# A change to a kernel

A Trainium2 kernel in Tile for eight cores. Each change is traced through the code before it is run; then its result is given, and at the end why.

## The inputs

From the reference program:

~~~python
D_MODEL = 2048
BATCH = 1
SEQ = 256
DEPTH = 1
GRID_W = 64
CTX_LEN = 256
N_HEADS_ATTN = 16
HEAD_DIM = 64
D_ATTN = N_HEADS_ATTN * HEAD_DIM
D_MIX = D_MODEL
D_CONV = D_MIX - D_ATTN
N_CONV_GROUPS = 16
CONV_WIDTH = 3
WIN_H = 8
WIN_W = 16
ROW_BLOCK = 2
D_FF = 5632
ROPE_BASE = 10000.0
EPS = 1e-6
N_MOD = 9
SPLITS = (D_ATTN, 2 * D_ATTN, 3 * D_ATTN, 3 * D_ATTN + D_CONV, 3 * D_ATTN + 2 * D_CONV)
D_IN = 3 * D_ATTN + 3 * D_CONV
kernel_name = "hybrid_na_shortconv_macaron_dit_layer"
_drawn_inputs = setup_float32
def setup_float32(seed: int = 0) -> dict:
    key = jax.random.key(0)
    ks = jax.random.split(key, 24)
    f32 = jnp.float32
    L, D = DEPTH, D_MODEL
    def nrm(k, shape, s):
        return jax.random.normal(k, shape, f32) * s
    def gain(k, shape):
        return 1.0 + 0.05 * jax.random.normal(k, shape, f32)
    return {
        "x": nrm(ks[0], (BATCH, SEQ, D), 1.0),
        "c": nrm(ks[1], (BATCH, D), 1.0),
        "ctx": nrm(ks[2], (BATCH, CTX_LEN, D), 1.0),
        "c_ctx": nrm(ks[3], (D,), 1.0),
        "w_ada": nrm(ks[4], (L, D, N_MOD * D), 0.5 * D ** -0.5),
        "b_ada": nrm(ks[5], (L, N_MOD * D), 0.02),
        "ff1_norm": gain(ks[6], (L, D)),
        "ff1_w_in": nrm(ks[7], (L, D, 2 * D_FF), D ** -0.5),
        "ff1_w_out": nrm(ks[8], (L, D_FF, D), D_FF ** -0.5),
        "mix_norm": gain(ks[9], (L, D)),
        "w_in": nrm(ks[10], (L, D, D_IN), D ** -0.5),
        "q_norm": gain(ks[11], (L, HEAD_DIM)),
        "k_norm": gain(ks[12], (L, HEAD_DIM)),
        "rpb": nrm(ks[13], (L, N_HEADS_ATTN, 2 * WIN_H - 1, 2 * WIN_W - 1), 0.1),
        "conv_w": nrm(ks[14], (L, CONV_WIDTH, D_CONV), CONV_WIDTH ** -0.5),
        "conv_b": nrm(ks[15], (L, D_CONV), 0.02),
        "out_norm_attn": gain(ks[16], (L, D_ATTN)),
        "out_norm_conv": gain(ks[17], (L, D_CONV)),
        "w_out": nrm(ks[18], (L, D_MIX, D), D_MIX ** -0.5),
        "ff2_norm": gain(ks[19], (L, D)),
        "ff2_w_in": nrm(ks[20], (L, D, 2 * D_FF), D ** -0.5),
        "ff2_w_out": nrm(ks[21], (L, D_FF, D), D_FF ** -0.5),
    }
def setup_float32(seed=0):
    import zlib
    import numpy as np
    out = dict(_drawn_inputs(seed))
    spreads = {}
    factors = {'ff1_norm': 7.116,
     'mix_norm': 2.911,
     'q_norm': 8.0,
     'k_norm': 8.0,
     'rpb': 40.716,
     'conv_b': 64.0,
     'out_norm_attn': 25.79,
     'out_norm_conv': 25.75,
     'ff2_norm': 8.0}
    for name, (base, spread) in spreads.items():
        noise = np.random.default_rng([zlib.crc32(name.encode()), seed]).standard_normal(out[name].shape)
        drawn = base * np.exp(spread * noise) if base else spread * noise
        out[name] = __import__('jax').numpy.asarray(drawn.astype(out[name].dtype))
    for name, factor in factors.items():
        out[name] = (out[name] * factor).astype(out[name].dtype)
    return out
def setup_inputs():
    return {k: jnp.asarray(v).astype(jnp.bfloat16) for k, v in setup_float32(0).items()}
~~~

## The kernel

This version passes the check below. Parts that the changes do not touch are left out, as marked.

~~~python
import numpy as np
import ml_dtypes
import concourse.bass as bass
import concourse.tile as tile
from concourse import mybir
BF = mybir.dt.bfloat16
F32 = mybir.dt.float32
F16 = mybir.dt.float16
HS = 2.0 ** -6
ALU = mybir.AluOpType
ACT = mybir.ActivationFunctionType
AX = mybir.AxisListType
GROUPS = [list(range(8))]
D = 2048
EPS = 1e-6
_ALL = ("core_a", "core_b", "hbm")
def input_shard_spec():
    return {
        "ff1_norm": (None, _ALL),
        "mix_norm": (None, _ALL),
        "ff2_norm": (None, _ALL),
        "rpb": (None, _ALL, None, None),
        "conv_w": (None, None, _ALL),
        "conv_b": (None, _ALL),
        "out_norm_attn": (None, _ALL),
        "out_norm_conv": (None, _ALL),
        "ff1_w_out": (None, _ALL, None),
    }
def _tables():
# ... lines 30 to 34 left out
    sn = np.concatenate([-np.sin(ar), np.sin(ar), -np.sin(ac), np.sin(ac)], 1)
    rope = np.stack([cs, sn], 0).astype(np.float32)
    rope = rope.reshape(2, 2, 128, 64).transpose(2, 0, 1, 3)
    qc = np.arange(64)
    st = np.clip(qc - 8, 0, 48)
# ... lines 40 to 42 left out
    mask = np.tile(m, (2, 4))[::-1]
    return np.ascontiguousarray(rope), np.ascontiguousarray(mask)
def kernel(tc, ins, outs):
    nc = tc.nc
    rope_np, mask_np = _tables()
    bf = ml_dtypes.bfloat16
    eye = np.eye(128, dtype=np.float32)
    consts = nc.inline_tensor(np.concatenate([eye, eye[::-1], mask_np], 1).astype(bf), name="cst_bf")
    eyef = nc.inline_tensor(eye, name="cst_eyef")
    ropet = nc.inline_tensor(rope_np.reshape(128, 256), name="cst_rope")
    SYNC = mybir.DependencyInfo(mybir.DependencyClass.Sync, mybir.DependencyReason.DATA)
    pid = nc.sync.partition_id()
    ET = mybir.EngineType
    with (
        tc.sbuf_pool(name="cst", bufs=1) as cp,
        tc.sbuf_pool(name="wts", bufs=1) as wp,
        tc.sbuf_pool(name="act", bufs=1) as ap,
        tc.psum_pool(name="ps", bufs=8) as pp,
        tc.manual_schedule(engines={ET.PE, ET.SP}),
    ):
        def T(shape, dt=F32, name=None, tag=None, pool=ap, **kw):
            return pool.tile(shape, dt, name=name, tag=tag or name, **kw)
        def PS(shape, dt=F32, name="bank"):
            return pp.tile(shape, dt, name=name, tag="bank")
        hist = []
        def bulk(out, in_, depth=3):
            i = nc.sync.dma_start(out=out, in_=in_)
            if len(hist) >= depth:
                tc.add_manual_dep(i.ins, hist[-depth].ins.name, SYNC, reason="throttle")
            hist.append(i)
            return i
        cs_raw = T([128, 2, 16], BF, "cs_raw")
        nc.scalar.dma_start(out=cs_raw[:, 0, :], in_=ins["c"][0].rearrange("(p k) -> p k", k=16))
        nc.scalar.dma_start(out=cs_raw[:, 1, :], in_=ins["c_ctx"].rearrange("(p k) -> p k", k=16))
        xt = [T([128, 2048], BF, f"xt{i}", tag=f"tok{i}") for i in range(2)]
        for i in range(2):
            nc.scalar.dma_start(out=xt[i][:], in_=ins["x"][0, i * 128:(i + 1) * 128, :])
        cbf = T([128, 512], BF, "cbf", pool=cp)
        nc.scalar.dma_start(out=cbf[:], in_=consts[:, :])
        ident = cbf[:, 0:128]
        anti = cbf[:, 128:256]
        eyf = T([128, 128], F32, "eyf", pool=cp)
        nc.scalar.dma_start(out=eyf[:], in_=eyef[:, :])
        mask = cbf[:, 256:512]
        par = T([32, 128], BF, "par", pool=cp)
        rows = [("ff1_norm", 0, 2), ("mix_norm", 2, 2), ("ff2_norm", 4, 2), ("out_norm_attn", 6, 1), ("out_norm_conv", 7, 1), ("conv_b", 11, 1)]
        for nm, r0, n in rows:
            nc.scalar.dma_start(out=par[r0:r0 + n, :], in_=ins[nm][0].rearrange("(r q) -> r q", q=128))
        nc.scalar.dma_start(out=par[8:11, :], in_=ins["conv_w"][0])
        bav = ins["b_ada"][0].rearrange("(j c q) -> j c q", c=16, q=128)
        wada = ins["w_ada"][0].rearrange("(p k) c -> p k c", k=16)
        ada_sb = {}
        ADA_SLOT = {1: "wq0", 0: "wq1", 2: "wm0", 4: "wm1", 3: "wm2", 5: "ada", 7: "wm0", 6: "wm1", 8: "wm2"}
        def load_ada(j):
            t = wp.tile([128, 16, 256], BF, name=f"ada{j}", tag=ADA_SLOT[j])
            for hf in range(2):
                bulk(t[:, hf * 8:(hf + 1) * 8, :], wada[:, hf * 8:(hf + 1) * 8, bass.ds(pid * 256 + j * 2048, 256)])
            ada_sb[j] = t
        load_ada(1)
        load_ada(0)
        for j in range(9):
            nc.sync.dma_start(out=par[12 + 2 * j:14 + 2 * j, :], in_=bav[j, bass.ds(pid * 2, 2), :])
        w1v = ins["ff1_w_in"][0].rearrange("(k p) (s c) -> p k s c", p=128, s=2)
        w2v = ins["ff2_w_in"][0].rearrange("(k p) (s c) -> p k s c", p=128, s=2)
        def load_ffin(v, nm):
            ts = []
            for k in range(16):
                t = wp.tile([128, 2, 704], BF, name=f"{nm}{k}", tag=f"ffin{k}")
                bulk(t[:], v[:, k, :, bass.ds(pid * 704, 704)])
                ts.append(t)
            return ts
        w1 = load_ffin(w1v, "w1_")
        xs = T([128, 2, 256], BF, "xs")
        csd = T([128, 2, 256], BF, "csd")
        nc.sync.dma_start(out=xs[:], in_=ins["x"][0].rearrange("(t p) c -> p t c", p=128)[:, :, bass.ds(pid * 256, 256)])
        nc.sync.dma_start(out=csd[:], in_=ins["ctx"][0].rearrange("(t p) c -> p t c", p=128)[:, :, bass.ds(pid * 256, 256)])
        ct = [T([128, 2048], BF, f"ct{i}", tag=f"tok{i}") for i in range(2)]
        for i in range(2):
            bulk(ct[i][:], ins["ctx"][0, i * 128:(i + 1) * 128, :])
        w1o = [wp.tile([128, 2, 2048], BF, name=f"w1o{i}", tag=f"wq{i}") for i in range(3)]
        for k in range(6):
            n = 128 if k < 5 else 64
            bulk(w1o[k // 2][:n, k % 2, :], ins["ff1_w_out"][0, k * 128:k * 128 + n, :])
        load_ada(2)
        load_ada(4)
        load_ada(3)
        wmix = [wp.tile([128, 16, 2, 128], BF, name=f"wmix{i}", tag=f"wm{i}") for i in range(3)]
        wmv = ins["w_in"][0].rearrange("(k p) (s c) -> p k s c", p=128, s=6)
        for i in range(3):
            for k in range(0, 16, 4):
                for s in range(2):
                    bulk(wmix[i][:, k:k + 4, s, :], wmv[:, k:k + 4, 2 * i + s, bass.ds(pid * 128, 128)])
        wo = wp.tile([128, 16, 256], BF, name="wo", tag="wo")
        wov = ins["w_out"][0].rearrange("(k p) c -> p k c", p=128)
        ones = T([128, 128], BF, "ones", pool=cp)
        nc.vector.memset(ones[:], 1.0)
        onesf = T([128, 128], F32, "onesf", pool=cp)
        nc.vector.memset(onesf[:], 1.0)
        ident16 = T([128, 128], F16, "ident16", pool=cp)
        nc.vector.tensor_copy(ident16[:], ident)
        csv = T([128, 16, 2], F16, "csv", pool=cp)
        for v in range(2):
            nc.scalar.activation(csv[:, :, v], cs_raw[:, v, :], ACT.Silu)
        I32 = mybir.dt.int32
        def rsqrt(dst, src, scale, bias, shape, nm):
            x = T(shape, F32, f"rqx{nm}")
            y = T(shape, F32, f"rqy{nm}")
            t = T(shape, F32, f"rqt{nm}")
            nc.vector.tensor_scalar(x[:], src, scale, bias, ALU.mult, ALU.add)
            nc.vector.tensor_scalar(t[:].bitcast(I32), x[:].bitcast(I32), 1, None, ALU.logical_shift_right)
            nc.vector.tensor_scalar(y[:].bitcast(I32), t[:].bitcast(I32), -1, 0x5F3759DF, ALU.mult, ALU.add)
            for it in range(3):
                nc.vector.tensor_tensor(t[:], y[:], y[:], ALU.mult)
                nc.vector.scalar_tensor_tensor(t[:], t[:], -0.5, x[:], ALU.mult, ALU.mult)
                nc.vector.scalar_tensor_tensor(dst if it == 2 else y[:], t[:], 1.5, y[:], ALU.add, ALU.mult)
        def norm_T(tiles, nm):
            xT = T([128, 16, 256], F16, f"{nm}nT", tag=f"{nm}nT")
            for i, t in enumerate(tiles):
                ss = T([128, 1], F32, f"{nm}ss{i}")
                junk = T([128, 2048], BF, f"junk{nm}{i}", tag="snd0")
                nc.scalar.activation(junk[:], t[:], ACT.Square, accum_out=ss[:])
                rs = T([128, 1], F32, f"{nm}rs{i}")
                rsqrt(rs[:], ss[:], 1.0 / D, EPS, [128, 1], f"{nm}{i}")
                t16 = t[:].bitcast(F16)
                nc.vector.tensor_scalar(t16, t[:], rs[:], None, ALU.mult)
                for g in range(2):
                    ps = PS([128, 8, 128], F16)
                    for k in range(8):
                        kk = g * 8 + k
                        nc.tensor.transpose(ps[:, k, :], t16[:, kk * 128:(kk + 1) * 128], ident16[:])
                    (nc.vector.tensor_copy if g else nc.scalar.copy)(xT[:, g * 8:(g + 1) * 8, i * 128:(i + 1) * 128], ps[:])
            return xT
        xnT = norm_T(xt, "x")
        pps = PS([128, 32], BF)
        nc.tensor.transpose(pps[:, :30], par[:30, :], ident[:30, :30])
        pt = T([128, 32], F32, "pt", pool=cp)
        nc.vector.tensor_copy(pt[:, :30], pps[:, :30])
        pb1 = T([128, 18], F32, "pb1", pool=cp)
        nc.vector.tensor_scalar(pb1[:], pt[:, 12:30], 1.0, None, ALU.add)
        def ada_mm(j):
            ps = PS([128, 2, 2], F32)
            for h in range(2):
                for k in range(16):
                    nc.tensor.matmul(ps[:, h, :], lhsT=ada_sb[j][:, k, h * 128:(h + 1) * 128], rhs=csv[:, k, :], start=(k == 0), stop=(k == 15))
            return ps
        def bias2(j, b=None):
            src = pt[:, 12 + 2 * j:14 + 2 * j] if b is None else b[:, 2 * j:2 * j + 2]
            return src.unsqueeze(2).to_broadcast([128, 2, 2])
        def ada_scale(j, grow, dst, mul=1.0):
            ps = ada_mm(j)
            t = T([128, 2, 2], F32, f"adat{j}")
            nc.vector.tensor_tensor(t[:], ps[:], bias2(j, pb1), ALU.add)
            g = pt[:, grow:grow + 2].unsqueeze(2).to_broadcast([128, 2, 2])
            if mul != 1.0:
                nc.vector.scalar_tensor_tensor(dst, t[:], float(mul), g, ALU.mult, ALU.mult)
            else:
                nc.vector.tensor_tensor(dst, t[:], g, ALU.mult)
        def ada_shift(j, dst):
            ps = ada_mm(j)
            nc.vector.tensor_tensor(dst, ps[:], bias2(j), ALU.add)
        def ada_gate(j, dst, mul):
            ps = ada_mm(j)
            nc.vector.tensor_tensor(dst, ps[:], bias2(j), ALU.add)
            if mul != 1.0:
                nc.vector.tensor_scalar(dst, dst, mul, None, ALU.mult)
        def ag(out, in_, pat, stream=None, extra=()):
            pairs = [(out, in_, pat)] + list(extra)
            with tc.collective(replica_groups=GROUPS, shared_outs=[o for o, _, _ in pairs], sems=1, stream=stream) as cc:
                (recv,) = cc.sems
                n = 0
                for o, i, p in pairs:
                    n += cc.remote_dma_broadcast_einops(o, i, remote_sem=recv, repeat=p, sizes={"a": 4, "p": 16} if "(a p)" in p else None)
                cc.wait_inc(recv, n, acquire=[o for o, _, _ in pairs])
        def a2a(out, in_, stream=None):
            with tc.collective(replica_groups=GROUPS, shared_outs=[out], sems=1, stream=stream) as cc:
                (recv,) = cc.sems
                n = cc.remote_dma_broadcast_einops(out, in_, remote_sem=recv, rearrange="R p S f -> S p R f")
                cc.wait_inc(recv, n, acquire=[out])
        m1s = T([128, 2, 4], F32, "m1s")
        m1 = T([128, 8, 2, 4], F32, "m1")
        ada_scale(1, 0, m1s[:, :, 0:2])
        ada_shift(0, m1s[:, :, 2:4])
        ag(m1[:].rearrange("p r h c -> p r (h c)"), m1s[:].rearrange("p h c -> p (h c)"), "R p f -> S p R f")
        def modulate_k(dst, src, mods, k, v):
            nc.vector.tensor_scalar(dst, src, mods[:, k // 2, k % 2, v:v + 1], mods[:, k // 2, k % 2, 2 + v:3 + v], ALU.mult, ALU.add)
        def lhs_in(w, k, f):
            c = f * 128 if f < 5 else (768 + (f - 5) * 128 if f < 10 else 640)
            return w[k][:].rearrange("p s c -> p (s c)")[:, c:c + 128]
        hx = xnT
        hidx = T([128, 6, 256], F16, "hidx")
        hidc = T([128, 6, 256], F16, "hidc")
        def silu_to(src, n, nm, p=128):
            t = T([128, n], F32, nm, tag={"s5x": "s50", "s5c": "s51"}.get(nm, nm))
            nc.scalar.activation(t[:p], src, ACT.Silu)
            return t
        def swiglu(dst, s, lo, hi):
            nc.vector.scalar_tensor_tensor(dst[0:64], lo, HS, s[0:64], ALU.mult, ALU.mult)
            if hi is not None:
                nc.vector.scalar_tensor_tensor(dst[64:128], hi, HS, s[64:128], ALU.mult, ALU.mult)
        banks = [PS([128, 512], F32) for _ in range(6)]
        for k in range(16):
            modulate_k(hx[:, k, :], xnT[:, k, :], m1, k, 0)
            for i in range(5):
                nc.tensor.matmul(banks[i][:, 0:256], lhsT=lhs_in(w1, k, i), rhs=hx[:, k, :], start=(k == 0), stop=(k == 15), skip_group_check=True)
                nc.tensor.matmul(banks[i][:, 256:512], lhsT=lhs_in(w1, k, 5 + i), rhs=hx[:, k, :], start=False, stop=(k == 15), skip_group_check=True)
            nc.tensor.matmul(banks[5][:, 0:256], lhsT=lhs_in(w1, k, 10), rhs=hx[:, k, :], start=(k == 0), stop=(k == 15), skip_group_check=True)
        prev = banks[5][64:128, 0:256]
        s5 = silu_to(banks[5][0:64, 0:256], 256, "s5x", 64)
        for i in range(5):
            s = silu_to(banks[i][:, 0:256], 256, f"sil{i % 2}")
            swiglu(hidx[:, i, :], s, prev, banks[i][0:64, 256:512])
            prev = banks[i][64:128, 256:512]
        swiglu(hidx[:, 5, :], s5, prev, None)
        cnT = norm_T(ct, "c")
        hc = cnT
        for k in range(16):
            modulate_k(hc[:, k, :], cnT[:, k, :], m1, k, 1)
        class FFIn:
            def __init__(self, w, h, n, nm):
                self.w, self.h, self.n, self.nm = w, h, n, nm
                ps = PS([128, n], F32)
                for k in range(16):
                    nc.tensor.matmul(ps[:], lhsT=lhs_in(w, k, 10), rhs=h(k), start=(k == 0), stop=(k == 15))
                self.prev = ps[64:128, :]
                self.s5 = silu_to(ps[0:64, :], n, f"s5{nm}", 64)
            def pair(self, i, dst, dst5):
                n = self.n
                ps = PS([128, 2, n], F32)
                for s in range(2):
                    for k in range(16):
                        nc.tensor.matmul(ps[:, s, :], lhsT=lhs_in(self.w, k, 5 * s + i), rhs=self.h(k), start=(k == 0), stop=(k == 15))
                s = silu_to(ps[:, 0, :], n, f"sil{i % 2}")
                swiglu(dst, s, self.prev, ps[0:64, 1, :])
                self.prev = ps[64:128, 1, :]
                if i == 4:
                    swiglu(dst5, self.s5, self.prev, None)
        ffc = FFIn(w1, lambda k: hc[:, k, :], 256, "c")
        ffc.pair(0, hidc[:, 0, :], None)
        class FF2In:
            def __init__(self, w, h, n, nm):
                self.w, self.h, self.n, self.nm = w, h, n, nm
                ps = PS([128, n + 1], F32)
                for k in range(16):
                    nc.tensor.matmul(ps[:], lhsT=lhs_in(w, k, 10), rhs=h[:, k, 0:n + 1], start=(k == 0), stop=(k == 15))
                self.ps0 = ps
            def begin(self, rb):
                n, self.rb, ps = self.n, rb, self.ps0
                bi = T([128, 1], F32, f"ffb5{self.nm}")
                nc.scalar.copy(bi[:], ps[:, n:n + 1])
                t = T([128, n], F32, f"fft5{self.nm}", tag="cgs")
                nc.vector.tensor_tensor(t[:], ps[:, 0:n], rb, ALU.mult)
                self.prev = (t[64:128], bi[64:128])
                self.s5 = T([128, n], F32, f"s5{self.nm}", tag=f"s5{self.nm[-1]}")
                nc.scalar.activation(self.s5[0:64], t[0:64], ACT.Silu, bias=bi[0:64], scale=1.0)
            def pair(self, i):
                n = self.n
                ps = PS([128, 2, n + 1], F32)
                for s in range(2):
                    for k in range(16):
                        nc.tensor.matmul(ps[:, s, :], lhsT=lhs_in(self.w, k, 5 * s + i), rhs=self.h[:, k, 0:n + 1], start=(k == 0), stop=(k == 15))
                return ps
            def finish(self, i, ps, dst, dst5):
                n = self.n
                bi = T([128, 2], F32, f"ffb{i % 3}")
# ... lines 307 to 309 left out
                s = T([128, n], F32, f"sil{i % 3}h", tag=f"sil{i % 2}")
                nc.scalar.activation(s[:], t[:, 0, :], ACT.Silu, bias=bi[:, 0:1], scale=1.0)
                nc.vector.scalar_tensor_tensor(dst[0:64], self.prev[0], self.prev[1], s[0:64], ALU.add, ALU.mult)
                nc.vector.scalar_tensor_tensor(dst[64:128], t[0:64, 1, :], bi[0:64, 1:2], s[64:128], ALU.add, ALU.mult)
                self.prev = (t[64:128, 1, :], bi[64:128, 1:2])
                if i == 4:
                    nc.vector.scalar_tensor_tensor(dst5[0:64], self.prev[0], self.prev[1], self.s5[0:64], ALU.add, ALU.mult)
        def shard_T(src, nm):
            o = T([128, 2, 256], F32, nm)
            ps = PS([128, 2, 256], BF)
            for h in range(2):
                for t in range(2):
                    nc.tensor.transpose(ps[:, h, t * 128:(t + 1) * 128], src[:, t, h * 128:(h + 1) * 128], ident)
            nc.vector.tensor_copy(o[:], ps[:])
            return o
        xTs = shard_T(xs, "xTs")
        cTs = shard_T(csd, "cTs")
        def ff1_out(hid, nm, filler=None):
            recvs = []
            for half in range(2):
                snd = T([128, 8, 256], F16, f"snd{nm}{half}", tag=f"snd{half}")
                rcv = T([128, 8, 256], F16, f"rcv{nm}{half}", tag=f"rcv{half}")
                for S in range(8):
                    d = S * 2 + half
                    ps = PS([128, 256], F32)
                    for k in range(6):
                        n = 128 if k < 5 else 64
                        nc.tensor.matmul(ps[:], lhsT=w1o[k // 2][:n, k % 2, d * 128:(d + 1) * 128], rhs=hid[:n, k, :], start=(k == 0), stop=(k == 5))
                    (nc.vector.tensor_copy if S % 2 else nc.scalar.copy)(snd[:, S, :], ps[:])
                a2a(rcv[:], snd[:])
                recvs.append(rcv)
            return recvs
        def resid(dst, rcv, base, gate):
            nc.vector.tensor_tensor(rcv[:, 0:4, :], rcv[:, 0:4, :], rcv[:, 4:8, :], ALU.add)
            nc.vector.tensor_tensor(rcv[:, 0:2, :], rcv[:, 0:2, :], rcv[:, 2:4, :], ALU.add)
            nc.vector.tensor_tensor(rcv[:, 0, :], rcv[:, 0, :], rcv[:, 1, :], ALU.add)
            nc.vector.scalar_tensor_tensor(dst, rcv[:, 0, :], gate, base, ALU.mult, ALU.add)
        def stats_col(dst, srcs, n):
            m = n // 128
            ps = PS([128, m], F32)
            for t in range(m):
                for i, q in enumerate(srcs):
                    nc.tensor.matmul(ps[:, t:t + 1], lhsT=q[:, t * 128:(t + 1) * 128], rhs=ones[:, 0:1], start=(i == 0), stop=(i == len(srcs) - 1))
            nc.vector.tensor_copy(dst, ps[:])
        def rstd_cols(r8, m, nm):
            r = T([128, m], F32, f"rc{nm}")
            nc.vector.tensor_reduce(r[:], r8.rearrange("p r m -> p m r"), AX.X, ALU.add)
            rsqrt(r[:], r[:], HS * HS / D, HS * HS * EPS, [128, m], f"c{nm}")
            return r
        def bcast_cols(dst, r, m, nm):
            ps = PS([128, m, 128], F32)
            for j in range(m):
                dg = T([128, 128], F32, f"dg{j}")
                nc.vector.tensor_scalar(dg[:], eyf[:], r[:, j:j + 1], None, ALU.mult)
                nc.tensor.matmul(ps[:, j, :], lhsT=onesf[:], rhs=dg[:], start=True, stop=True)
            nc.scalar.copy(dst, ps[:])
        FT = {"x": "xnT", "c": "cnT", "f0": "tok0", "f1": "tok1"}
        def share_res(x1, gm, sh, n, nm):
            m = n // 128
            xb = T([128, 2, n + 2], F16, f"xb{nm}")
            sq = T([128, 2, n], BF, f"sq{nm}", tag="sq")
            for h in range(2):
# ... lines 372 to 375 left out
            stats_col(col[:], [sq[:, 0, :], sq[:, 1, :]], n)
            full = T([128, 8, 2, n + 2], F16, f"full{nm}", tag=FT[nm])
            r8 = T([128, 8, m], F32, f"r8{nm}")
            ag(full[:].rearrange("p r h f -> p r (h f)"), xb[:].rearrange("p h f -> p (h f)"), "R p f -> S p R f",
               extra=[(r8[:], col[:], "R p f -> S p R f")])
            return full[:].rearrange("p r h f -> p (r h) f"), rstd_cols(r8[:], m, nm)
        rx = ff1_out(hidx, "x")
        SQD = float(np.sqrt(D))
# ... lines 384 to 393 left out
        for hf in range(2):
            bulk(wo[:, hf * 8:(hf + 1) * 8, :], wov[:, hf * 8:(hf + 1) * 8, bass.ds(pid * 256, 256)])
        for i in range(1, 3):
            ffc.pair(i, hidc[:, i, :], hidc[:, 5, :])
# ... lines 398 to 400 left out
        rc = ff1_out(hidc, "c")
        w2 = load_ffin(w2v, "w2_")
        w2o = [wp.tile([128, 2, 8, 256], BF, name=f"w2o{i}", tag=f"wq{i}") for i in range(3)]
        w2l = wp.tile([128, 4, 256], BF, name="w2l", tag="w2l")
        w2ov = ins["ff2_w_out"][0].rearrange("(r f) c -> f r c", r=8)
        for k in range(5):
            bulk(w2o[k // 2][:, k % 2], w2ov[k * 128:(k + 1) * 128, :, bass.ds(pid * 256, 256)])
        for r in range(8):
            bulk(w2l[r * 16:(r + 1) * 16], ins["ff2_w_out"][0, r * 704 + 640:(r + 1) * 704, :].rearrange("(a p) c -> p a c", p=16)[:, :, bass.ds(pid * 256, 256)])
        rope = T([128, 2, 2, 64], F32, "rope", pool=cp)
        nc.gpsimd.dma_start(out=rope[:].rearrange("p a b c -> p (a b c)"), in_=ropet[:, :])
        qkg = T([128, 2, 64], BF, "qkg", pool=cp)
        nc.gpsimd.dma_start(out=qkg[:, 0, :], in_=ins["q_norm"][0].partition_broadcast(128))
        nc.gpsimd.dma_start(out=qkg[:, 1, :], in_=ins["k_norm"][0].partition_broadcast(128))
        ctab = T([128, 2, 4, 64], F32, "ctab", pool=cp)
        stab = T([128, 2, 4, 64], F32, "stab", pool=cp)
        kg8 = T([128, 2, 64], F32, "kg8", pool=cp)
        for g in range(4):
            qk = g // 2
            mul = 1.0 if qk == 0 else 8.0
            for tt in range(2):
                nc.vector.scalar_tensor_tensor(ctab[:, tt, g, :], rope[:, 0, tt, :], mul, qkg[:, qk, :], ALU.mult, ALU.mult)
                so = stab[:, tt, g, :].rearrange("p (b j i) -> p b j i", b=2, j=2)
                si = rope[:, 1, tt, :].rearrange("p (b j i) -> p b j i", b=2, j=2)
                gi = qkg[:, qk, :].rearrange("p (b j i) -> p b j i", b=2, j=2)
                for j in range(2):
                    nc.vector.scalar_tensor_tensor(so[:, :, j, :], si[:, :, j, :], mul, gi[:, :, 1 - j, :], ALU.mult, ALU.mult)
        for g in range(2):
            nc.vector.tensor_scalar(kg8[:, g, :], qkg[:, 1, :], 8.0, None, ALU.mult)
        bias = T([128, 2, 2, 256], BF, "bias", pool=cp)
        rp = ins["rpb"]
        for qt in range(2):
            for h in range(2):
                for a in range(2):
                    off = h * 465 + (7 - (2 * qt + 1 - a)) * 31 + 15 - 63
                    src = bass.AP(rp[:].tensor if hasattr(rp, "__getitem__") else rp, off, [[1, 64], [31, 4], [1, 64]])
                    nc.gpsimd.dma_start(out=bias[a * 64:(a + 1) * 64, qt, h, :].rearrange("p (r c) -> p r c", r=4), in_=src)
                nc.vector.tensor_tensor(bias[:, qt, h, :], bias[:, qt, h, :], mask, ALU.add)
        qT = T([128, 256], F16, "qT")
        kT = T([128, 512], F16, "kT")
        vv = T([128, 4, 128], BF, "vv")
        SCD = 64 * EPS
        def head_rstd(src, ng, nm):
            sq = T([128, ng * 64], F32, f"hsq{nm}", tag=f"ta{nm[-1]}")
            nc.scalar.activation(sq[:], src, ACT.Square)
            ss = T([128, ng], F32, f"hss{nm}")
            nc.vector.tensor_reduce(ss[:], sq[:].rearrange("p (g d) -> p g d", d=64), AX.X, ALU.add)
            rsqrt(ss[:], ss[:], 1.0, SCD, [128, ng], f"h{nm}")
            return ss
        bcol = T([128, 5], F32, "bcol")
        psb = PS([128, 5], F32)
        for j, (h, s) in enumerate([(hmx, 0), (hmx, 1), (hmx, 2)]):
            for k in range(16):
                nc.tensor.matmul(psb[:, j:j + 1], lhsT=wmix[s // 2][:, k, s % 2, :], rhs=h[:, k, 256:257], start=(k == 0), stop=(k == 15))
# ... lines 455 to 457 left out
        qkn = []
        for tt in range(2):
            ps = PS([128, 384], F32)
            for k in range(16):
                lh = hmx[:, k, tt * 128:(tt + 1) * 128]
                nc.tensor.matmul(ps[:, 0:256], lhsT=lh, rhs=wmix[0][:, k, :, :], start=(k == 0), stop=(k == 15), skip_group_check=True)
                nc.tensor.matmul(ps[:, 256:384], lhsT=lh, rhs=wmix[1][:, k, 0, :], start=False, stop=(k == 15), skip_group_check=True)
            qkv = T([128, 384], F32, f"qkv{tt}")
            nc.vector.scalar_tensor_tensor(qkv[:], ps[:], rcx[:, tt:tt + 1], brow[:].rearrange("p a b -> p (a b)"), ALU.mult, ALU.add)
            nc.scalar.copy(vv[:, tt, :], qkv[:, 256:384])
            rs = head_rstd(qkv[:, 0:256], 4, f"x{tt}")
            t1 = T([128, 256], F32, f"t1_{tt}", tag=f"tb{tt}")
            t2 = T([128, 256], F32, f"t2_{tt}", tag=f"tc{tt}")
            nc.vector.tensor_tensor(t1[:], qkv[:, 0:256], ctab[:, tt].rearrange("p g d -> p (g d)"), ALU.mult)
            pv = qkv[:, 0:256].rearrange("p (g j i) -> p g j i", j=2, i=16)
            t2v = t2[:].rearrange("p (g j i) -> p g j i", j=2, i=16)
            sv = stab[:, tt].rearrange("p g (b j i) -> p (g b) j i", j=2, i=16)
            for j in range(2):
                nc.vector.tensor_tensor(t2v[:, :, j, :], pv[:, :, 1 - j, :], sv[:, :, j, :], ALU.mult)
            nc.vector.tensor_tensor(t1[:], t1[:], t2[:], ALU.add)
            o = T([128, 256], F16, f"qkn{tt}")
            nc.vector.tensor_tensor(o[:].rearrange("p (g d) -> p g d", d=64), t1[:].rearrange("p (g d) -> p g d", d=64), rs[:].unsqueeze(2).to_broadcast([128, 4, 64]), ALU.mult)
            qkn.append(o)
# ... lines 481 to 490 left out
        for s in range(3):
# ... lines 492 to 494 left out
            ct3.append(t)
        for tt in range(2):
            ps = PS([128, 2, 128], F16)
            for g in range(2):
                nc.tensor.transpose(ps[:, g, :], qkn[tt][:, g * 128:(g + 1) * 128], ident16[:])
            nc.scalar.copy(qT[:, tt * 128:(tt + 1) * 128], ps[:, 0, :])
            nc.scalar.copy(kT[:, tt * 128:(tt + 1) * 128], ps[:, 1, :])
        zp = T([128, 258], F32, "zp", tag="xs")
        nc.vector.memset(zp[:], 0.0)
        nc.scalar.activation(ct3[1][:], ct3[1][:], ACT.Identity, bias=cb[:, 1:2], scale=1.0)
        nc.vector.scalar_tensor_tensor(zp[:, 1:257], ct3[2][:], cb[:, 2:3], ct3[1][:], ALU.add, ALU.mult)
        yc = T([128, 256], F32, "yc")
        nc.vector.tensor_scalar(yc[:], zp[:, 0:256], pt[:, 8:9], pt[:, 11:12], ALU.mult, ALU.add)
        nc.vector.scalar_tensor_tensor(yc[:], zp[:, 1:257], pt[:, 9:10], yc[:], ALU.mult, ALU.add)
        nc.vector.scalar_tensor_tensor(yc[:], zp[:, 2:258], pt[:, 10:11], yc[:], ALU.mult, ALU.add)
        nc.vector.scalar_tensor_tensor(yc[:], ct3[0][:], cb[:, 0:1], yc[:], ALU.add, ALU.mult)
        csq = T([128, 256], BF, "csq")
        nc.scalar.activation(csq[:], yc[:], ACT.Square)
        ccol = T([128, 2], F32, "ccol")
        cvs = T([128, 256], BF, "cvs")
        nc.vector.tensor_scalar(cvs[:], yc[:], pt[:, 7:8], None, ALU.mult)
        cvf = T([128, 8, 256], BF, "cvf", tag="snd0")
        c8 = T([128, 8, 2], F32, "c8")
# ... lines 518 to 530 left out
        kcn = []
        for tt in range(2):
            ps = PS([128, 256], F32)
            for k in range(16):
# ... lines 535 to 550 left out
        for tt in range(2):
# ... lines 552 to 558 left out
        prt = {}
        def score(qt, h):
            ps = PS([128, 512], F32)
            nc.tensor.matmul(ps[:, 0:256], lhsT=anti, rhs=bias[:, qt, h, :], start=True, stop=False)
# ... lines 563 to 574 left out
            return pr
        def attn_out(qt, prs):
            pts = []
            for h in range(2):
# ... lines 579 to 614 left out
        SQC = float(np.sqrt(1024.0))
# ... lines 616 to 685 left out
~~~

## The check

Each version is built for the chip and then run in the instruction-level simulator with its race detector on. The run must end, and the outputs must be finite and agree with the reference within bounds. A version can fail by a data race, a semaphore race, a deadlock, NaN or inf, wrong values, a read of memory that it has not written, or a refusal by the build. The simulator fills memory that was never written with NaN and refuses most reads of bytes that still belong to an earlier tile. Tile gives a tile its slot at its first write; tiles of one tag take their slots in the order in which the code first writes them, while other ready work may be reordered; a deadlock over slots is found when the kernel is built.

## Change 1, to the kernel above

~~~diff
--- before.py
+++ after.py
@@ -58,7 +58,7 @@
         tc.sbuf_pool(name="wts", bufs=1) as wp,
         tc.sbuf_pool(name="act", bufs=1) as ap,
         tc.psum_pool(name="ps", bufs=8) as pp,
-        tc.manual_schedule(engines={ET.PE, ET.SP}),
+        tc.manual_schedule(engines={ET.PE, ET.SP, ET.Pool}),
     ):
         def T(shape, dt=F32, name=None, tag=None, pool=ap, **kw):
             return pool.tile(shape, dt, name=name, tag=tag or name, **kw)
@@ -78,17 +78,12 @@
         for i in range(2):
             nc.scalar.dma_start(out=xt[i][:], in_=ins["x"][0, i * 128:(i + 1) * 128, :])
         cbf = T([128, 512], BF, "cbf", pool=cp)
-        nc.scalar.dma_start(out=cbf[:], in_=consts[:, :])
+        nc.gpsimd.dma_start(out=cbf[:], in_=consts[:, :])
         ident = cbf[:, 0:128]
         anti = cbf[:, 128:256]
-        eyf = T([128, 128], F32, "eyf", pool=cp)
-        nc.scalar.dma_start(out=eyf[:], in_=eyef[:, :])
         mask = cbf[:, 256:512]
         par = T([32, 128], BF, "par", pool=cp)
         rows = [("ff1_norm", 0, 2), ("mix_norm", 2, 2), ("ff2_norm", 4, 2), ("out_norm_attn", 6, 1), ("out_norm_conv", 7, 1), ("conv_b", 11, 1)]
-        for nm, r0, n in rows:
-            nc.scalar.dma_start(out=par[r0:r0 + n, :], in_=ins[nm][0].rearrange("(r q) -> r q", q=128))
-        nc.scalar.dma_start(out=par[8:11, :], in_=ins["conv_w"][0])
         bav = ins["b_ada"][0].rearrange("(j c q) -> j c q", c=16, q=128)
         wada = ins["w_ada"][0].rearrange("(p k) c -> p k c", k=16)
         ada_sb = {}
@@ -99,26 +94,34 @@
                 bulk(t[:, hf * 8:(hf + 1) * 8, :], wada[:, hf * 8:(hf + 1) * 8, bass.ds(pid * 256 + j * 2048, 256)])
             ada_sb[j] = t
         load_ada(1)
+        nc.sync.dma_start(out=par[12:30, :].rearrange("(j c) q -> j c q", c=2), in_=bav[:, bass.ds(pid * 2, 2), :])
         load_ada(0)
-        for j in range(9):
-            nc.sync.dma_start(out=par[12 + 2 * j:14 + 2 * j, :], in_=bav[j, bass.ds(pid * 2, 2), :])
+        for nm, r0, n in rows:
+            nc.gpsimd.dma_start(out=par[r0:r0 + n, :], in_=ins[nm][0].rearrange("(r q) -> r q", q=128))
+        nc.gpsimd.dma_start(out=par[8:11, :], in_=ins["conv_w"][0])
+        eyf = T([128, 128], F32, "eyf", pool=cp)
+        nc.gpsimd.dma_start(out=eyf[:], in_=eyef[:, :])
         w1v = ins["ff1_w_in"][0].rearrange("(k p) (s c) -> p k s c", p=128, s=2)
         w2v = ins["ff2_w_in"][0].rearrange("(k p) (s c) -> p k s c", p=128, s=2)
-        def load_ffin(v, nm):
+        def load_ffin(v, nm, hook=None):
             ts = []
             for k in range(16):
+                if hook:
+                    hook(k)
                 t = wp.tile([128, 2, 704], BF, name=f"{nm}{k}", tag=f"ffin{k}")
                 bulk(t[:], v[:, k, :, bass.ds(pid * 704, 704)])
                 ts.append(t)
             return ts
-        w1 = load_ffin(w1v, "w1_")
+        ct = [T([128, 2048], BF, f"ct{i}", tag=f"rcv{i}") for i in range(2)]
+        def ctx_hook(k):
+            if k in (6, 9):
+                i = (k - 6) // 3
+                bulk(ct[i][:], ins["ctx"][0, i * 128:(i + 1) * 128, :])
+        w1 = load_ffin(w1v, "w1_", ctx_hook)
         xs = T([128, 2, 256], BF, "xs")
         csd = T([128, 2, 256], BF, "csd")
         nc.sync.dma_start(out=xs[:], in_=ins["x"][0].rearrange("(t p) c -> p t c", p=128)[:, :, bass.ds(pid * 256, 256)])
         nc.sync.dma_start(out=csd[:], in_=ins["ctx"][0].rearrange("(t p) c -> p t c", p=128)[:, :, bass.ds(pid * 256, 256)])
-        ct = [T([128, 2048], BF, f"ct{i}", tag=f"tok{i}") for i in range(2)]
-        for i in range(2):
-            bulk(ct[i][:], ins["ctx"][0, i * 128:(i + 1) * 128, :])
         w1o = [wp.tile([128, 2, 2048], BF, name=f"w1o{i}", tag=f"wq{i}") for i in range(3)]
         for k in range(6):
             n = 128 if k < 5 else 64
@@ -145,19 +148,24 @@
             nc.scalar.activation(csv[:, :, v], cs_raw[:, v, :], ACT.Silu)
         I32 = mybir.dt.int32
         def rsqrt(dst, src, scale, bias, shape, nm):
+            m = shape[1]
             x = T(shape, F32, f"rqx{nm}")
             y = T(shape, F32, f"rqy{nm}")
             t = T(shape, F32, f"rqt{nm}")
-            nc.vector.tensor_scalar(x[:], src, scale, bias, ALU.mult, ALU.add)
+            nc.vector.tensor_scalar(x[:], src, 256.0 * scale, 256.0 * bias, ALU.mult, ALU.add)
             nc.vector.tensor_scalar(t[:].bitcast(I32), x[:].bitcast(I32), 1, None, ALU.logical_shift_right)
             nc.vector.tensor_scalar(y[:].bitcast(I32), t[:].bitcast(I32), -1, 0x5F3759DF, ALU.mult, ALU.add)
-            for it in range(3):
-                nc.vector.tensor_tensor(t[:], y[:], y[:], ALU.mult)
-                nc.vector.scalar_tensor_tensor(t[:], t[:], -0.5, x[:], ALU.mult, ALU.mult)
-                nc.vector.scalar_tensor_tensor(dst if it == 2 else y[:], t[:], 1.5, y[:], ALU.add, ALU.mult)
-        def norm_T(tiles, nm):
-            xT = T([128, 16, 256], F16, f"{nm}nT", tag=f"{nm}nT")
-            for i, t in enumerate(tiles):
+            for off in (-3.0, -12.0):
+                o = dst if off == -12.0 else y[:]
+                if m <= 2:
+                    for c in range(m):
+                        nc.vector.scalar_tensor_tensor(t[:, c:c + 1], y[:, c:c + 1], y[:, c:c + 1], x[:, c:c + 1], ALU.mult, ALU.mult)
+                else:
+                    nc.vector.tensor_tensor(t[:], y[:], y[:], ALU.mult)
+                    nc.vector.tensor_tensor(t[:], t[:], x[:], ALU.mult)
+                nc.vector.scalar_tensor_tensor(o, t[:], off, y[:], ALU.add, ALU.mult)
+        def norm_T(xT, i, t, nm):
+            if True:
                 ss = T([128, 1], F32, f"{nm}ss{i}")
                 junk = T([128, 2048], BF, f"junk{nm}{i}", tag="snd0")
                 nc.scalar.activation(junk[:], t[:], ACT.Square, accum_out=ss[:])
@@ -171,8 +179,10 @@
                         kk = g * 8 + k
                         nc.tensor.transpose(ps[:, k, :], t16[:, kk * 128:(kk + 1) * 128], ident16[:])
                     (nc.vector.tensor_copy if g else nc.scalar.copy)(xT[:, g * 8:(g + 1) * 8, i * 128:(i + 1) * 128], ps[:])
-            return xT
-        xnT = norm_T(xt, "x")
+        xnT = T([128, 16, 256], F16, "xnT")
+        cnT = T([128, 16, 256], F16, "cnT")
+        for i in range(2):
+            norm_T(xnT, i, xt[i], "x")
         pps = PS([128, 32], BF)
         nc.tensor.transpose(pps[:, :30], par[:30, :], ident[:30, :30])
         pt = T([128, 32], F32, "pt", pool=cp)
@@ -223,6 +233,35 @@
         ada_scale(1, 0, m1s[:, :, 0:2])
         ada_shift(0, m1s[:, :, 2:4])
         ag(m1[:].rearrange("p r h c -> p r (h c)"), m1s[:].rearrange("p h c -> p (h c)"), "R p f -> S p R f")
+        rope = T([128, 2, 2, 64], F32, "rope", pool=cp)
+        nc.gpsimd.dma_start(out=rope[:].rearrange("p a b c -> p (a b c)"), in_=ropet[:, :])
+        qkg = T([128, 2, 64], BF, "qkg", pool=cp)
+        nc.gpsimd.dma_start(out=qkg[:, 0, :], in_=ins["q_norm"][0].partition_broadcast(128))
+        nc.gpsimd.dma_start(out=qkg[:, 1, :], in_=ins["k_norm"][0].partition_broadcast(128))
+        ctab = T([128, 2, 4, 64], F32, "ctab", pool=cp)
+        stab = T([128, 2, 4, 64], F32, "stab", pool=cp)
+        kg8 = T([128, 2, 64], F32, "kg8", pool=cp)
+        for g in range(4):
+            qk = g // 2
+            mul = 1.0 if qk == 0 else 8.0
+            for tt in range(2):
+                nc.vector.scalar_tensor_tensor(ctab[:, tt, g, :], rope[:, 0, tt, :], mul, qkg[:, qk, :], ALU.mult, ALU.mult)
+                so = stab[:, tt, g, :].rearrange("p (b j i) -> p b j i", b=2, j=2)
+                si = rope[:, 1, tt, :].rearrange("p (b j i) -> p b j i", b=2, j=2)
+                gi = qkg[:, qk, :].rearrange("p (b j i) -> p b j i", b=2, j=2)
+                for j in range(2):
+                    nc.vector.scalar_tensor_tensor(so[:, :, j, :], si[:, :, j, :], mul, gi[:, :, 1 - j, :], ALU.mult, ALU.mult)
+        for g in range(2):
+            nc.vector.tensor_scalar(kg8[:, g, :], qkg[:, 1, :], 8.0, None, ALU.mult)
+        bias = T([128, 2, 2, 256], BF, "bias", pool=cp)
+        rp = ins["rpb"]
+        for qt in range(2):
+            for h in range(2):
+                for a in range(2):
+                    off = h * 465 + (7 - (2 * qt + 1 - a)) * 31 + 15 - 63
+                    src = bass.AP(rp[:].tensor if hasattr(rp, "__getitem__") else rp, off, [[1, 64], [31, 4], [1, 64]])
+                    nc.gpsimd.dma_start(out=bias[a * 64:(a + 1) * 64, qt, h, :].rearrange("p (r c) -> p r c", r=4), in_=src)
+                nc.vector.tensor_tensor(bias[:, qt, h, :], bias[:, qt, h, :], mask, ALU.add)
         def modulate_k(dst, src, mods, k, v):
             nc.vector.tensor_scalar(dst, src, mods[:, k // 2, k % 2, v:v + 1], mods[:, k // 2, k % 2, 2 + v:3 + v], ALU.mult, ALU.add)
         def lhs_in(w, k, f):
@@ -241,11 +280,16 @@
                 nc.vector.scalar_tensor_tensor(dst[64:128], hi, HS, s[64:128], ALU.mult, ALU.mult)
         banks = [PS([128, 512], F32) for _ in range(6)]
         for k in range(16):
+            if k in (9, 12):
+                i = (k - 9) // 3
+                norm_T(cnT, i, ct[i], "c")
             modulate_k(hx[:, k, :], xnT[:, k, :], m1, k, 0)
             for i in range(5):
                 nc.tensor.matmul(banks[i][:, 0:256], lhsT=lhs_in(w1, k, i), rhs=hx[:, k, :], start=(k == 0), stop=(k == 15), skip_group_check=True)
                 nc.tensor.matmul(banks[i][:, 256:512], lhsT=lhs_in(w1, k, 5 + i), rhs=hx[:, k, :], start=False, stop=(k == 15), skip_group_check=True)
             nc.tensor.matmul(banks[5][:, 0:256], lhsT=lhs_in(w1, k, 10), rhs=hx[:, k, :], start=(k == 0), stop=(k == 15), skip_group_check=True)
+        for k in range(16):
+            modulate_k(cnT[:, k, :], cnT[:, k, :], m1, k, 1)
         prev = banks[5][64:128, 0:256]
         s5 = silu_to(banks[5][0:64, 0:256], 256, "s5x", 64)
         for i in range(5):
@@ -253,10 +297,7 @@
             swiglu(hidx[:, i, :], s, prev, banks[i][0:64, 256:512])
             prev = banks[i][64:128, 256:512]
         swiglu(hidx[:, 5, :], s5, prev, None)
-        cnT = norm_T(ct, "c")
         hc = cnT
-        for k in range(16):
-            modulate_k(hc[:, k, :], cnT[:, k, :], m1, k, 1)
         class FFIn:
             def __init__(self, w, h, n, nm):
                 self.w, self.h, self.n, self.nm = w, h, n, nm
@@ -407,35 +448,6 @@
             bulk(w2o[k // 2][:, k % 2], w2ov[k * 128:(k + 1) * 128, :, bass.ds(pid * 256, 256)])
         for r in range(8):
             bulk(w2l[r * 16:(r + 1) * 16], ins["ff2_w_out"][0, r * 704 + 640:(r + 1) * 704, :].rearrange("(a p) c -> p a c", p=16)[:, :, bass.ds(pid * 256, 256)])
-        rope = T([128, 2, 2, 64], F32, "rope", pool=cp)
-        nc.gpsimd.dma_start(out=rope[:].rearrange("p a b c -> p (a b c)"), in_=ropet[:, :])
-        qkg = T([128, 2, 64], BF, "qkg", pool=cp)
-        nc.gpsimd.dma_start(out=qkg[:, 0, :], in_=ins["q_norm"][0].partition_broadcast(128))
-        nc.gpsimd.dma_start(out=qkg[:, 1, :], in_=ins["k_norm"][0].partition_broadcast(128))
-        ctab = T([128, 2, 4, 64], F32, "ctab", pool=cp)
-        stab = T([128, 2, 4, 64], F32, "stab", pool=cp)
-        kg8 = T([128, 2, 64], F32, "kg8", pool=cp)
-        for g in range(4):
-            qk = g // 2
-            mul = 1.0 if qk == 0 else 8.0
-            for tt in range(2):
-                nc.vector.scalar_tensor_tensor(ctab[:, tt, g, :], rope[:, 0, tt, :], mul, qkg[:, qk, :], ALU.mult, ALU.mult)
-                so = stab[:, tt, g, :].rearrange("p (b j i) -> p b j i", b=2, j=2)
-                si = rope[:, 1, tt, :].rearrange("p (b j i) -> p b j i", b=2, j=2)
-                gi = qkg[:, qk, :].rearrange("p (b j i) -> p b j i", b=2, j=2)
-                for j in range(2):
-                    nc.vector.scalar_tensor_tensor(so[:, :, j, :], si[:, :, j, :], mul, gi[:, :, 1 - j, :], ALU.mult, ALU.mult)
-        for g in range(2):
-            nc.vector.tensor_scalar(kg8[:, g, :], qkg[:, 1, :], 8.0, None, ALU.mult)
-        bias = T([128, 2, 2, 256], BF, "bias", pool=cp)
-        rp = ins["rpb"]
-        for qt in range(2):
-            for h in range(2):
-                for a in range(2):
-                    off = h * 465 + (7 - (2 * qt + 1 - a)) * 31 + 15 - 63
-                    src = bass.AP(rp[:].tensor if hasattr(rp, "__getitem__") else rp, off, [[1, 64], [31, 4], [1, 64]])
-                    nc.gpsimd.dma_start(out=bias[a * 64:(a + 1) * 64, qt, h, :].rearrange("p (r c) -> p r c", r=4), in_=src)
-                nc.vector.tensor_tensor(bias[:, qt, h, :], bias[:, qt, h, :], mask, ALU.add)
         qT = T([128, 256], F16, "qT")
         kT = T([128, 512], F16, "kT")
         vv = T([128, 4, 128], BF, "vv")
~~~

### Trace

1. The hunks in order.
 - `manual_schedule` gains `ET.Pool`.
 - `cbf`, `eyf`, the `par` rows and `conv_w` move from the scalar queue to gpsimd.
 - Nine SP loads of `par[12+2j:14+2j]` become one load after `load_ada(1)`.
 - `load_ffin` gains a hook. `ct` moves from tags `tok{i}` to `rcv{i}` and loads before `w1_6` and `w1_9`.
 - `rsqrt` is rewritten with a factor of 256 and two iterations.
 - `norm_T` handles one token tile per call. `xnT` and `cnT` are made by the caller.
 - `rope`, `qkg`, `ctab`, `stab`, `kg8` and `bias` are set up right after the first `ag`.
 - The context norms go inside the x loop at k=9 and k=12, and the context modulation follows that loop.

2. `rsqrt` algebra. Let v be the old x, so the new x is 256v and the seed is y ≈ v^-0.5/16.
 - Pass one computes t = y²x, then y1 = (t−3)y. That is −2 times the Newton result n, where n = y(3−t)/2.
 - Pass two computes t = 4n²x, then (4n²x−12)(−2n) = 8n(3−n²x), which is 16 times the next Newton result. That result approximates v^-0.5/16, so the output is v^-0.5 with a positive sign.
 - A seed error of about 3.4% becomes about 0.17%, then about 5e-6. Dropping the third iteration costs nothing at the bf16/f16 precision used here.
 - The bias is scaled too: `256.0 * bias`.

3. `rsqrt` operands and aliasing.
 - For m ≤ 2 the line is `scalar_tensor_tensor(t[:, c:c + 1], y[:, c:c + 1], y[:, c:c + 1], x[:, c:c + 1], ...)`. With m=1, c is 0; with m=2, c is 0 and then 1.
 - The scalar is a [128,1] F32 column, which the Trainium skill allows as a pointer scalar. All inputs start at partition 0, so its quadrant hang condition is not met.
 - For m=4 (`head_rstd` with ng=4) the else branch gives the same t = y·y·x.
 - `rsqrt(r[:], r[:], ...)` passes dst = src. The source is consumed by the first instruction into `x`, and `dst` is written only at −12. No value is lost.

4. `ct` in `rcv{i}`: could a2a data land on a live `ct`?
 - `ct` is 2048 × 2 = 4096 bytes per partition, and `rcv` is 8 × 256 × 2 = 4096.
 - First writes under `rcv0` are ct0 (SP load at k=6), then rcvx0. The last readers of ct0 are the transposes in `norm_T(cnT, 0, ...)`, which come before `ff1_out(hidx, "x")` in PE order.
 - `shared_outs=[out]` declares rcv as the collective's output, so the tile is tracked and the slot is handed over after those reads. The slot size is unchanged.
 - `tok{i}` now goes from xt directly to the later tiles of that tag. xt is last read by the x transposes, long before that.

5. SP order. Does a `ct` load block a weight the PE needs first?
 - At hook trips k=6 and k=9 the slots rcv0 and rcv1 have had no earlier tile, so the bulk waits only on the throttle (three loads back).
 - The PE reaches the ct0 transposes at trip 9, after consuming `w1_0` to `w1_8`. ct0 was issued before `w1_6`, and ct1 before `w1_9` (needed at trip 12).
 - The w1 loads have fresh ffin slots and need no PE progress. w1o in wq0 and wq1 waits for `ada_mm(1)` and `ada_mm(0)`, which precede the loop and do not read ct. No cycle closes.

6. PSUM inside the loop: are there enough slots?
 - `banks` holds six from trip 0 to after trip 15, and two remain.
 - `norm_T` at trip 9 writes two [128,8,128] F16 tiles, 2048 bytes each and one bank each. Each is freed by its scalar or vector copy.
 - Trip 12 needs two again. Slots come from a free pool, so it reuses that pair rather than an occupied `banks` slot. Its copies depend only on its transposes and not on the accumulation, so the PE can go on.
 - The transposes write other banks than the open groups, so the zero region of an open accumulation is not touched.

7. cnT data and loop variables.
 - Trip 9 fills columns 0:128 for all 16 k, and trip 12 fills 128:256. `modulate_k(cnT[:, k, :], cnT[:, k, :], m1, k, 1)` then runs after both, once per k and in place. `hc = cnT` follows, and the second modulation is removed, so none is applied twice.
 - The inserted `i` is overwritten by `for i in range(5)` and not needed afterwards.
 - `junkc0` and `junkc1` take `snd0` before sndx0, as before in code order.

8. Early table setup.
 - `bias` reads `mask`, a slice of `cbf` loaded earlier on gpsimd. `ctab` and `stab` read `rope` and `qkg`, loaded just above. Names, shapes and access patterns are the moved text.
 - The pool `cp` has bufs=1 with one tag each, so an earlier first write adds no space.
 - With Pool in program order, these loads follow the constant loads and the first collective's Pool work, if any. That collective needs `m1s`, which needs csv, ada0, ada1 and `pt`; `pt` needs `par` and `ident`, whose loads sit before it on Pool or SP. None needs rope or bias, so no circular wait appears.

9. `par`: who writes rows 0 to 29? Rows 0–7 and 11 come from `rows`, and 8–10 from `conv_w`. Rows 12–29 come from `par[12:30, :].rearrange("(j c) q -> j c q", c=2)`.
 - By index, trip (j=0,c=0) names row 12, (4,1) names row 21 and (8,1) names row 29. The source `bav[:, bass.ds(pid * 2, 2), :]` is [9,2,128] with the same j and c. The intended values equal those of the nine loads.
 - The destination's second dimension steps a whole partition. The Trainium skill (DMA page) warns that, on the chip, such an SBUF pattern builds and takes the partition from dim 0 only, except a destination walked through a DGE shape register. Read that way, rows 13, 15, …, 29 would stay unwritten and `nc.tensor.transpose(pps[:, :30], par[:30, :], ...)` would read NaN.
 - The printed code does not show which form the load is lowered to, nor whether the simulator follows that reading or the flat indexing the view expresses. This is a live risk.

10. Correction to the weight of step 9. The check runs in the simulator, and in flat indexing the view covers each of the 18 rows exactly once. The failure therefore follows only if the chip's dim-0 reading is modelled there.

11. Weighing. Arithmetic, slots, banks, order and tile lifetimes all close. Omitted lines (`_tables`, share_res, later `rsqrt` callers) remain unseen. The riskiest access is the merged `par` load: the rearranged view names rows 12–29 once each, which is the line that closes it under flat indexing, while a dim-0 reading would fail first as a read of unwritten memory (G). A narrow pass is the forecast.

Verdict before the run: it passes the check (chance of passing: 57 in 100).

### Result

The version read memory that it had not written, or went out of bounds.

~~~text
concourse.bass_interp.WorkerFailure: Worker process crashed during simulation: 1 (exit code 1), 2 (exit code 1), 3 (exit code 1), 4 (exit code 1), 5 (exit code 1), 6 (exit code 1), 7 (exit code 1), 8 (exit code 1)
Worker 1 raised ValueError: par_119: access pattern [[256, 9], [1, 256]] at element offset 1536, with 2-byte elements, spans bytes [0, 512) of each partition, counted from the tensor's first byte there, but the tensor's bytes there are [0, 256). On trn2 a run past the end does not wrap into the next partition: it lands on whatever is allocated after the tensor in the same one. Keep the access inside the tensor, or allocate one tensor that covers the whole range
(The other workers' errors are in this exception's `raised`, and on stderr.)
~~~

## Trying a fix

Step 9 found it. In the message, offset 1536 is row 12 × 128; [256, 9] steps two rows, and [1, 256] joins the c pair into one 512-byte run where par_119 has 256 bytes. Each load must span whole rows from dim 0, as one load per j does.

~~~diff
--- before.py
+++ after.py
@@ -95,5 +95,6 @@
             ada_sb[j] = t
         load_ada(1)
-        nc.sync.dma_start(out=par[12:30, :].rearrange("(j c) q -> j c q", c=2), in_=bav[:, bass.ds(pid * 2, 2), :])
+        for j in range(9):
+            nc.sync.dma_start(out=par[12 + 2 * j:14 + 2 * j, :], in_=bav[j, bass.ds(pid * 2, 2), :])
         load_ada(0)
         for nm, r0, n in rows:
~~~

Each of the nine loads names two partitions through dim 0 and 128 elements within a row, so rows 12 to 29 are all written and no run leaves its row. They stay between the two load_ada calls on SP, take no new slot and need no PE progress. The crash hid everything after it: the moved context norms, the rcv slots shared with ct, Pool in program order and the shorter rsqrt remain untested, with left-out callers a modest risk. Chance of passing: 83 in 100.

The patched version passed the check.

The run confirms that nine loads, each naming two rows through dim 0, cure the refused access, and that the rest of the change passes beside them; it was not run on a chip. No order is added. The merging of nine SP loads into one is given up, while their earlier place, between `load_ada(1)` and `load_ada(0)`, is kept. No run tested the other hunks one by one.

## Why change 1 failed

Only the first dimension of an SBUF pattern chooses partitions; every later step stays inside the partition. The Trainium skill's DMA page states this rule, and the message states what follows from it here: a run past the end does not wrap into the next partition. Before the change each load wrote `par[12 + 2 * j:14 + 2 * j, :]`, whose rows are dim 0.

A chip would be harmed (not run): by that page the c=1 halves would land in whatever follows `par`. The page's exemption for a shape-register destination is not shown to apply.

The trace in hindsight. Step 11 went wrong, and step 10 led to it by lowering the weight of a right warning. Step 9 found the line and cited the right warning: "The destination's second dimension steps a whole partition." It then left open whether the simulator follows "the flat indexing the view expresses". Step 10 made the failure conditional on that, and step 11 closed the access on each row being named once.

That closing line was an assumption. A count of distinct rows in flat indexing proves nothing where only the first dimension reaches partitions.

The width sum was never done. It needs no run: the later dimensions of the view cover two rows' worth of elements, and a partition of `par` holds one. Unless the exemption applies, that shows the access leaving the tensor, whichever rows were meant.

Step 11 also named the wrong first symptom. Step 9 rightly says that the dim-0 reading leaves rows unwritten, but step 11 expected that it "would fail first as a read of unwritten memory", while the run was stopped at the out-of-bounds access itself.

To carry over. When several DMAs into an SBUF tile are merged through a rearranged destination, check that only the first dimension steps partitions, and that the later dimensions together, from where the access starts, fit in one partition's bytes of the tile. By the DMA page, a destination walked through a DGE shape register may step partitions in later dimensions, so rely on that only where it is shown.
